# A change to a kernel

A Trainium2 kernel in Tile. Each change is traced through the code before it is run; then its result is given, and at the end why.

## The inputs

From the reference program:

~~~python
D_MODEL = 1024
BATCH = 1
SEQ = 256
DEPTH = 1
D_A = D_MODEL // 2
GMLP_GROUPS = 4
GMLP_CHUNK = 128
D_B = D_MODEL // 2
CONV_WIDTH = 31
HEAD_DIM = 64
N_HEADS = D_MODEL // 128
D_C = N_HEADS * HEAD_DIM
MOBA_BLOCK = 256
MOBA_TOPK = 3
Q_CHUNK = 128
N_BRANCH = 3
D_BRANCH = 512
W_IN_COLS = 3 * D_A + 3 * D_B + 4 * D_C + N_BRANCH * D_MODEL
ALPHA = (2 * DEPTH) ** 0.25
BETA = (8 * DEPTH) ** -0.25
LN_EPS = 1e-5
kernel_name = "hybrid_gmlp_conformer_moba_deepnorm"
_first_inputs = setup_inputs
_narrow_inputs = setup_inputs
_drawn_inputs = setup_inputs
def setup_inputs(seed: int = 0) -> dict:
    key = jax.random.key(seed)
    ks = jax.random.split(key, 16)
    f32 = jnp.float32
    cg_t = GMLP_CHUNK
    return {
        "x": jax.random.normal(ks[0], (BATCH, SEQ, D_MODEL), f32),
        "w_in": jax.random.normal(ks[1], (DEPTH, D_MODEL, W_IN_COLS), f32) * D_MODEL ** -0.5,
        "sg_w": jax.random.normal(ks[2], (DEPTH, GMLP_GROUPS, cg_t, cg_t), f32) * cg_t ** -0.5,
        "sg_b": 1.0 + 0.01 * jax.random.normal(ks[3], (DEPTH, GMLP_GROUPS, cg_t), f32),
        "v_ln_g": 1.0 + 0.02 * jax.random.normal(ks[4], (DEPTH, D_A), f32),
        "v_ln_b": 0.02 * jax.random.normal(ks[5], (DEPTH, D_A), f32),
        "conv_w": jax.random.normal(ks[6], (DEPTH, CONV_WIDTH, D_B), f32) * CONV_WIDTH ** -0.5,
        "conv_b": 0.02 * jax.random.normal(ks[7], (DEPTH, D_B), f32),
        "cv_ln_g": 1.0 + 0.02 * jax.random.normal(ks[8], (DEPTH, D_B), f32),
        "cv_ln_b": 0.02 * jax.random.normal(ks[9], (DEPTH, D_B), f32),
        "w_branch": jax.random.normal(ks[10], (DEPTH, N_BRANCH, D_BRANCH, D_MODEL), f32) * (D_BRANCH ** -0.5) * BETA,
        "w_out": jax.random.normal(ks[11], (DEPTH, D_MODEL, D_MODEL), f32) * (D_MODEL ** -0.5) * BETA,
        "ln_g": 1.0 + 0.02 * jax.random.normal(ks[12], (DEPTH, D_MODEL), f32),
        "ln_b": 0.02 * jax.random.normal(ks[13], (DEPTH, D_MODEL), f32),
    }
def setup_inputs(seed=0):
    import zlib
    import numpy as np
    out = dict(_first_inputs(seed))
    spreads = {}
    factors = {'sg_b': 8.0,
     'v_ln_g': 8.0,
     'v_ln_b': 8.0,
     'conv_b': 8.0,
     'cv_ln_g': 8.0,
     'cv_ln_b': 8.0,
     'ln_g': 2.886,
     'ln_b': 2.747}
    for name, (base, spread) in spreads.items():
        noise = np.random.default_rng([zlib.crc32(name.encode()), seed]).standard_normal(out[name].shape)
        drawn = base * np.exp(spread * noise) if base else spread * noise
        out[name] = jnp.asarray(drawn.astype(out[name].dtype))
    for name, factor in factors.items():
        out[name] = (out[name] * factor).astype(out[name].dtype)
    return out
def setup_inputs(seed=0):
    out = dict(_narrow_inputs(seed))
    wider = {'sg_b': 12.0,
     'v_ln_g': 9.47,
     'v_ln_b': 8.46,
     'cv_ln_g': 8.6,
     'cv_ln_b': 8.63,
     'ln_g': 3.24,
     'ln_b': 3.25}
    for name, times in wider.items():
        mean = out[name].mean()
        out[name] = (mean + times * (out[name] - mean)).astype(out[name].dtype)
    return out
def setup_inputs(seed=0):
    import zlib
    import numpy as np
    out = dict(_drawn_inputs(seed))
    spreads = {}
    factors = {}
    for name, (base, spread) in spreads.items():
        noise = np.random.default_rng([zlib.crc32(name.encode()), seed]).standard_normal(out[name].shape)
        drawn = base * np.exp(spread * noise) if base else spread * noise
        out[name] = jnp.asarray(drawn.astype(out[name].dtype))
    for name, factor in factors.items():
        out[name] = (out[name] * factor).astype(out[name].dtype)
    return out
~~~

## The kernel

This version passes the check below.

~~~python
from contextlib import ExitStack
import concourse.bass as bass
import concourse.tile as tile
from concourse import mybir
from concourse.masks import make_identity
from concourse._compat import with_exitstack
F32 = mybir.dt.float32
F32R = mybir.dt.float32r
BF16 = mybir.dt.bfloat16
AF = mybir.ActivationFunctionType
ALU = mybir.AluOpType
AX = mybir.AxisListType
P = 128
S = 256
D = 1024
KD = D // P
DA = 512
G = 4
H = 8
HD = 64
TAPS = 31
NCH = 4
EPS = 1e-5
ALPHA = 2.0 ** 0.25
BIG = 3.0e38
DIST = 384
WARM = 14
STORES = ((0, 448), (448, 800), (800, 1024))
CONV = 3
SPLITS = {2: 4, 3: 4, 4: 2, 38: 2, 39: 2, 40: 4, 41: 4}
A_U, A_V, A_G, B_VAL, B_GLU, B_G, C_Q, C_K, C_V, C_G, MERGE = [DA * i for i in range(11)]
PLAN = [
    ("tok", "a_v", A_V), ("ch", "c_q", C_Q), ("ch", "c_k", C_K), ("ch", "b_glu", B_GLU),
    ("ch", "b_val", B_VAL), ("tok", "c_v", C_V), ("tok", "a_u", A_U), ("tok", "a_g", A_G),
    ("ch", "c_g", C_G), ("ch", "b_g", B_G),
    ("tok", "m0a", MERGE), ("tok", "m0b", MERGE + 512), ("br", "br0", 0),
    ("tok", "m2a", MERGE + 2 * D), ("tok", "m2b", MERGE + 2 * D + 512), ("br", "br2", 2),
    ("tok", "m1a", MERGE + D), ("tok", "m1b", MERGE + D + 512), ("br", "br1", 1),
    ("out", "out", 0), ("out", "out", 512),
]
NW = 2 * len(PLAN)
def lay_out_weights(np, w_in, w_branch, w_out):
    parts = []
    for kind, _, c in PLAN:
        for half in range(2):
            if kind == "tok":
                a = w_in[512 * half:512 * (half + 1), c:c + 512].reshape(4, P, 1, 512)
            elif kind == "ch":
                a = w_in[:, c + 256 * half:c + 256 * (half + 1)].reshape(8, P, 2, P)
            elif kind == "br":
                a = w_branch[c][:, 512 * half:512 * (half + 1)].reshape(4, P, 1, 512)
            else:
                a = w_out[512 * half:512 * (half + 1), c:c + 512].reshape(4, P, 1, 512)
            parts.append(a.transpose(1, 2, 0, 3).reshape(P, 2048))
    return np.stack(parts)
@with_exitstack
def hybrid_kernel(ctx: ExitStack, tc: tile.TileContext, xt, x, wts, sgw, chan, rows, out):
    nc = tc.nc
    const = ctx.enter_context(tc.tile_pool(name="const", bufs=1))
    wp = ctx.enter_context(tc.tile_pool(name="wp", bufs=4))
    big = ctx.enter_context(tc.tile_pool(name="big", bufs=17))
    work = ctx.enter_context(tc.tile_pool(name="work", bufs=2))
    mm_ps = ctx.enter_context(tc.tile_pool(name="mm_ps", bufs=4, space=bass.MemoryType.PSUM))
    aux_ps = ctx.enter_context(tc.tile_pool(name="aux_ps", bufs=4, space=bass.MemoryType.PSUM))
    def one(shape, name, dt=F32):
        return const.tile(shape, dt, name=name)
    def four(shape, name, dt=F32):
        return big.tile([P, *shape], dt, name=name, tag="four")
    def steps(n, pieces):
        return [slice(n // pieces * i, n // pieces * (i + 1)) for i in range(pieces)]
    def split(hi, lo, src):
        nc.scalar.copy(hi, src)
        nc.vector.tensor_tensor(lo, src, hi.bitcast(F32), op=ALU.subtract)
    def mm3(o, s, m, start, stop):
        nc.tensor.matmul(o, s[0], m[0], start=start, stop=False)
        nc.tensor.matmul(o, s[0], m[1], start=False, stop=False)
        nc.tensor.matmul(o, s[1], m[0], start=False, stop=stop)
    xh = [four([4, S], f"xh{n}", F32R) for n in range(2)]
    xl = [four([4, S], f"xl{n}", F32R) for n in range(2)]
    raws, his, los = {}, {}, {}
    def load(i, pieces=1):
        raws[i] = wp.tile([P, 2048], F32, name="raw", bufs=5)
        for w in steps(2048, pieces):
            nc.sync.dma_start(raws[i][:, w], wts[i][:, w])
    def split_w(i, pieces=1):
        his[i] = wp.tile([P, 2048], F32R, name="hi")
        los[i] = wp.tile([P, 2048], F32R, name="lo")
        for w in steps(2048, pieces):
            split(his[i][:, w], los[i][:, w], raws[i][:, w])
    idle = one([P, S], "idle", BF16)
    nc.vector.memset(idle, 0.0)
    spare = aux_ps.tile([P, 512], F32, name="aux")
    for _ in range(WARM):
        nc.tensor.matmul(spare[:, 0:S], idle[:, 0:P], idle, start=True, stop=True)
    xr = [four([4, S], f"xr{n}") for n in range(2)]
    for i in range(2):
        raws[i] = wp.tile([P, 2048], F32, name="raw", bufs=5)
        his[i] = wp.tile([P, 2048], F32R, name="hi")
        los[i] = wp.tile([P, 2048], F32R, name="lo")
    for k in range(KD):
        q, kk = divmod(k, 4)
        nc.sync.dma_start(xr[q][:, kk], xt[:, k])
        for n in steps(512, 2 if k == 0 else 1):
            w = slice(512 * kk + n.start, 512 * kk + n.stop)
            nc.sync.dma_start(raws[q][:, w], wts[q][:, w])
    load(2, 2)
    for k in range(KD):
        q, kk = divmod(k, 4)
        with tc.manual_schedule(engines={mybir.EngineType.Activation, mybir.EngineType.DVE}):
            split(xh[q][:, kk], xl[q][:, kk], xr[q][:, kk])
            for n in steps(512, 2 if k == 0 else 1):
                w = slice(512 * kk + n.start, 512 * kk + n.stop)
                split(his[q][:, w], los[q][:, w], raws[q][:, w])
    load(3, 2)
    ident = one([P, P], "ident")
    make_identity(nc, ident)
    ch = one([P, NCH, TAPS + 4], "ch")
    sg_raw = one([P, G, P], "sg_raw")
    vec = four([2, DA], "vec")
    vg, vb = vec[:, 0], vec[:, 1]
    nhalf = one([P, 2], "nhalf")
    nc.gpsimd.memset(nhalf, -0.5)
    ones = one([P, P], "ones")
    nc.gpsimd.memset(ones, 1.0 / DA)
    dist = one([P, DIST], "dist")
    nc.gpsimd.iota(dist[:, 0:P], pattern=[[-1, P]], base=0, channel_multiplier=1,
                   allow_small_or_imprecise_dtypes=True)
    nc.gpsimd.iota(dist[:, P:], pattern=[[-1, S]], base=P, channel_multiplier=1,
                   allow_small_or_imprecise_dtypes=True)
    nc.gpsimd.affine_select(out=dist[:, 0:P], in_=dist[:, 0:P], compare_op=ALU.is_ge, fill=BIG,
                            base=0, pattern=[[-1, P]], channel_multiplier=1)
    nc.gpsimd.affine_select(out=dist[:, P:], in_=dist[:, P:], compare_op=ALU.is_ge, fill=BIG,
                            base=P, pattern=[[-1, S]], channel_multiplier=1)
    glu = one([P, NCH, TAPS - 1 + S], "glu")
    nc.gpsimd.memset(glu[:, :, 0:TAPS - 1], 0.0)
    def load_vec():
        nc.sync.dma_start(vec.rearrange("p a d -> p (a d)"), rows[0:1024].partition_broadcast(P))
    def more_loads():
        nc.sync.dma_start(ch, chan)
        nc.sync.dma_start(sg_raw, sgw)
        nc.gpsimd.affine_select(out=sg_raw, in_=sg_raw, compare_op=ALU.is_ge, fill=0.0, base=0,
                                pattern=[[0, G], [1, P]], channel_multiplier=-1)
    def rstd_of(var, name):
        n = var.shape[1]
        ve = work.tile([P, n], F32, name=name + "e")
        nc.vector.tensor_scalar(ve, var, EPS, None, op0=ALU.add)
        r = work.tile([P, n], F32, name=name)
        nc.gpsimd.tensor_tensor(r, ve, nhalf[:, 0:n], op=ALU.pow)
        return r
    def layer_norm_rows(dst, src, mean, rstd, g, b):
        nc.vector.scalar_tensor_tensor(dst, src, mean, g, op0=ALU.subtract, op1=ALU.mult)
        nc.vector.scalar_tensor_tensor(dst, dst, rstd, b, op0=ALU.mult, op1=ALU.add)
    def gemm_tok(i, cons, mid):
        pts = [mm_ps.tile([P, 512], F32, name="mm") for _ in range(2)]
        for k in range(KD):
            q, kk = divmod(k, 4)
            for n in steps(512, 2 if (i, k) == (0, 0) else 1):
                cols = slice(512 * kk + n.start, 512 * kk + n.stop)
                w = (his[i + q][:, cols], los[i + q][:, cols])
                for t in range(2):
                    mm3(pts[t][:, n], tuple(z[q][:, kk, P * t:P * (t + 1)] for z in (xh, xl)), w,
                        k == 0 and n.start == 0, k == KD - 1)
            if k == 3:
                mid()
        for t in range(2):
            cons(t, pts[t])
    def gemm_ch(i):
        pt = mm_ps.tile([P, 2, S], F32, name="mm")
        for c in range(2):
            for k in range(KD):
                cols = slice(P * (KD * c + k), P * (KD * c + k + 1))
                mm3(pt[:, c], (his[i][:, cols], los[i][:, cols]),
                    (xh[k // 4][:, k % 4], xl[k // 4][:, k % 4]), k == 0, k == KD - 1)
        return pt
    vn = four([2, DA], "vn")
    ya = four([2, DA], "ya")
    def use_a_v(t, pt):
        st = work.tile([P, 6], F32, name="st")
        nc.vector.bn_stats(st, pt)
        mv = work.tile([P, 2], F32, name="mv")
        nc.vector.bn_aggr(mv, st)
        r = rstd_of(mv[:, 1:2], "vr")
        layer_norm_rows(vn[:, t], pt, mv[:, 0:1], r, vg, vb)
    def spatial(t):
        pz = aux_ps.tile([P, G, P], F32, name="aux")
        for g in range(G):
            nc.tensor.matmul(pz[:, g], sg_raw[:, g], vn[:, t, P * g:P * (g + 1)], start=True, stop=True)
        nc.vector.tensor_tensor(ya[:, t].rearrange("p (g c) -> p g c", g=G), pz,
                                ch[:, :, TAPS + 3, None].to_broadcast([P, G, P]), op=ALU.add)
    sig = four([NCH, S], "sig")
    cv = four([NCH, S], "cv")
    def use_b_glu(h):
        def cons(pt):
            nc.scalar.activation(sig[:, 2 * h:2 * h + 2], pt, AF.Sigmoid)
        return cons
    def use_b_val(h):
        def cons(pt):
            nc.vector.tensor_tensor(glu[:, 2 * h:2 * h + 2, TAPS - 1:], pt, sig[:, 2 * h:2 * h + 2],
                                    op=ALU.mult)
        return cons
    def conv(j):
        for c in range(NCH):
            src = glu[:, c, j:j + S]
            w = ch[:, c, j:j + 1]
            if j == 0:
                nc.vector.tensor_scalar(cv[:, c], src, w, ch[:, c, TAPS:TAPS + 1], op0=ALU.mult,
                                        op1=ALU.add)
            else:
                nc.vector.scalar_tensor_tensor(cv[:, c], src, w, cv[:, c], op0=ALU.mult, op1=ALU.add)
    taps = iter(range(TAPS))
    def convs(n):
        for _, j in zip(range(n), taps):
            conv(j)
    yh, yl = {}, {}
    gate_b, gate_c = four([NCH, S], "gate_b"), four([NCH, S], "gate_c")
    def new_y(n):
        yh[n], yl[n] = four([NCH, S], f"yh{n}", F32R), four([NCH, S], f"yl{n}", F32R)
    def over_channels(src, name):
        a = work.tile([P, 2, S], F32, name=name + "a", bufs=1)
        nc.gpsimd.tensor_tensor(a, src[:, 0:2], src[:, 2:4], op=ALU.add)
        b = work.tile([P, S], F32, name=name + "b", bufs=1)
        nc.gpsimd.tensor_tensor(b, a[:, 0], a[:, 1], op=ALU.add)
        return b
    sums = {}
    def conv_mean():
        convs(TAPS)
        sums[0] = over_channels(cv, "cs")
    def conv_centre():
        pm = aux_ps.tile([P, 512], F32, name="aux")
        nc.tensor.matmul(pm[:, 0:S], ones, sums[0], start=True, stop=True)
        nc.vector.tensor_tensor(cv, cv, pm[:, None, 0:S].to_broadcast([P, NCH, S]), op=ALU.subtract)
        sq = four([NCH, S], "sq")
        nc.scalar.activation(sq, cv, AF.Square)
        sums[1] = over_channels(sq, "cs")
    def conv_var():
        pv = aux_ps.tile([P, 512], F32, name="aux")
        for t in range(2):
            nc.tensor.matmul(pv[:, 2 * t:2 * t + 2], sums[1][:, P * t:P * (t + 1)], ones[:, 0:2],
                             start=True, stop=True)
        sums[2] = rstd_of(pv[:, 0:4:2], "br")
    def conv_scale():
        pr = aux_ps.tile([P, 512], F32, name="aux")
        for t in range(2):
            nc.tensor.transpose(pr[:, P * t:P * (t + 1)], sums[2][:, t:t + 1].to_broadcast([P, P]),
                                ident)
        nc.vector.tensor_tensor(cv, cv, pr[:, None, 0:S].to_broadcast([P, NCH, S]), op=ALU.mult)
    def conv_gate():
        for c in range(NCH):
            nc.scalar.activation(cv[:, c], cv[:, c], AF.Silu, bias=ch[:, c, TAPS + 2:TAPS + 3],
                                 scale=ch[:, c, TAPS + 1:TAPS + 2])
        y = four([NCH, S], "y1")
        nc.vector.tensor_tensor(y, cv, gate_b, op=ALU.mult)
        new_y(1)
        split(yh[1], yl[1], y)
    qs, kd, kl = ([four([NCH, S], f"{n}{r}", F32R) for r in range(2)] for n in ("qs", "kd", "kl"))
    own = (slice(0, HD), slice(HD, P))
    for r in range(2):
        nc.gpsimd.memset(kl[r][own[1 - r]].bitcast(F32), 0.0)
    v = four([2, DA], "v")
    def use_q(h):
        def cons(pt):
            c = slice(2 * h, 2 * h + 2)
            for r in range(2):
                d, e = own[r], own[1 - r]
                nc.scalar.mul(qs[r][d, c], pt[d], HD ** -0.5)
                nc.vector.scalar_tensor_tensor(qs[r][e, c], pt[d], HD ** -0.5,
                                               qs[r][d, c].bitcast(F32), op0=ALU.mult,
                                               op1=ALU.subtract)
        return cons
    def use_k(h):
        def cons(pt):
            c = slice(2 * h, 2 * h + 2)
            for r in range(2):
                d, e = own[r], own[1 - r]
                split(kd[r][d, c], kl[r][d, c], pt[d])
                nc.scalar.copy(kd[r][e, c], pt[d])
        return cons
    def use_v(t, pt):
        nc.scalar.copy(v[:, t], pt)
    lg = [four([2, DIST], f"lg{j}") for j in range(H // 2)]
    nmax, tot, inv = (one([P, 2, H], n) for n in ("nmax", "tot", "inv"))
    parts = (slice(0, P), slice(P, DIST))
    def scores(j):
        pq = [aux_ps.tile([P, 512], F32, name="aux") for _ in range(2)]
        for r in range(2):
            for t in range(2):
                keys, ts = slice(0, P * (t + 1)), slice(P * t, P * (t + 1))
                nc.tensor.matmul(pq[r][:, parts[t]], qs[r][:, j, ts], kd[r][:, j, keys], start=True,
                                 stop=False)
                nc.tensor.matmul(pq[r][:, parts[t]], qs[r][:, j, ts], kl[r][:, j, keys], start=False,
                                 stop=True)
        for r in range(2):
            nc.vector.scalar_tensor_tensor(lg[j][:, r], dist, -(2.0 ** -(2 * j + r + 1.0)),
                                           pq[r][:, 0:DIST], op0=ALU.mult, op1=ALU.add)
    def softmax(j):
        hs = slice(2 * j, 2 * j + 2)
        for t in range(2):
            nc.vector.tensor_reduce(nmax[:, t, hs], lg[j][:, :, parts[t]], axis=AX.X, op=ALU.max,
                                    negate=True)
        for r in range(2):
            h = 2 * j + r
            for t in range(2):
                e = lg[j][:, r, parts[t]]
                nc.scalar.activation(e, e, AF.Exp, bias=nmax[:, t, h:h + 1],
                                     accum_out=tot[:, t, h:h + 1])
        nc.vector.reciprocal(inv[:, :, hs], tot[:, :, hs])
        for r in range(2):
            for t in range(2):
                e = lg[j][:, r, parts[t]]
                nc.scalar.mul(e, e, inv[:, t, 2 * j + r:2 * j + r + 1])
    att, turned = {}, {}
    def turn(j):
        for r in range(2):
            pt = aux_ps.tile([P, 512], F32, name="aux")
            for b in range(3):
                nc.tensor.transpose(pt[:, P * b:P * (b + 1)], lg[j][:, r, P * b:P * (b + 1)], ident)
            turned[r] = work.tile([P, DIST], F32, name="turned")
            nc.scalar.copy(turned[r], pt[:, 0:DIST])
    def values(j):
        if j % 2 == 0:
            att[j // 2] = aux_ps.tile([P, 2, S], F32, name="aux")
        for b, (keys, q) in enumerate(((0, slice(0, S)), (1, slice(P, S)))):
            for r in range(2):
                d = HD * (2 * j + r)
                w = turned[r][:, 0:S] if b == 0 else turned[r][:, S:]
                nc.tensor.matmul(att[j // 2][HD * r:HD * (r + 1), j % 2, q], v[:, keys, d:d + HD], w,
                                 start=b == 0, stop=b == 1)
        if j % 2 == 1:
            h = j // 2
            if h == 0:
                new_y(2)
            c = slice(2 * h, 2 * h + 2)
            y = work.tile([P, 2, S], F32, name="y")
            nc.vector.tensor_tensor(y, gate_c[:, c], att[h], op=ALU.mult)
            split(yh[2][:, c], yl[2][:, c], y)
    def use_a_u(t, pt):
        nc.vector.tensor_tensor(ya[:, t], ya[:, t], pt, op=ALU.mult)
    def use_a_g(t, pt):
        gate = work.tile([P, DA], F32, name="ga")
        nc.scalar.activation(gate, pt, AF.Silu)
        nc.vector.tensor_tensor(ya[:, t], ya[:, t], gate, op=ALU.mult)
    def turn_split(dst, t, src):
        pt = aux_ps.tile([P, NCH, P], F32, name="aux")
        for c in range(NCH):
            nc.tensor.transpose(pt[:, c], src[:, P * c:P * (c + 1)], ident)
        split(*(z[:, :, P * t:P * (t + 1)] for z in dst), pt)
    def turn_a(t):
        if t == 0:
            new_y(0)
        turn_split((yh[0], yl[0]), t, ya[:, t])
    def use_gate(gate):
        def for_half(h):
            return lambda pt: nc.scalar.activation(gate[:, 2 * h:2 * h + 2], pt, AF.Silu)
        return for_half
    gates, mixed, mth, mtl, xres, res = {}, {}, {}, {}, {}, {}
    def use_merge(n):
        def cons(t, pt):
            if t == 0:
                gates[n] = four([2, 512], "gate")
            nc.scalar.activation(gates[n][:, t], pt, AF.Sigmoid)
        return cons
    def branch(i, n):
        first, last = n == 0, n == 1
        for t in range(2):
            for half in range(2):
                pt = mm_ps.tile([P, 512], F32, name="mm")
                for c in range(NCH):
                    a = tuple(z[n][:, c, P * t:P * (t + 1)] for z in (yh, yl))
                    cols = slice(512 * c, 512 * (c + 1))
                    mm3(pt, a, (his[i + half][:, cols], los[i + half][:, cols]), c == 0, c == NCH - 1)
                if first and half == 0:
                    mixed[t] = four([D], f"mixed{t}")
                m, g = mixed[t][:, 512 * half:512 * (half + 1)], gates[half][:, t]
                if first:
                    nc.vector.tensor_tensor(m, g, pt, op=ALU.mult)
                else:
                    nc.vector.tensor_tensor(g, g, pt, op=ALU.mult)
                    nc.vector.tensor_tensor(m, m, g, op=ALU.add)
                if last and (t, half) != (0, 0):
                    turn_mixed(*((0, 0) if t == 0 else (half, 1 - half)))
    def turn_mixed(t, half):
        if t == 0:
            mth[half], mtl[half] = (four([NCH, S], f"mt{w}{half}", F32R) for w in "hl")
        turn_split((mth[half], mtl[half]), t, mixed[t][:, 512 * half:512 * (half + 1)])
    fin = one([P, 2, 4, 6], "fin")
    fvec = {}
    def late_loads():
        for t in range(2):
            xres[t] = four([D], f"xres{t}")
            nc.sync.dma_start(xres[t], x[P * t:P * (t + 1)])
        for n in range(2):
            fvec[n] = four([D], f"fvec{n}")
            r0 = 1024 + D * n
            nc.sync.dma_start(fvec[n], rows[r0:r0 + D].partition_broadcast(P))
    def out_part(i, t, c0, cols, n):
        pt = mm_ps.tile([P, 512], F32, name="mm")
        for k in range(KD):
            q, kk = divmod(k, 4)
            w0 = 512 * kk + c0 % 512
            w = (his[i + q][:, w0:w0 + cols], los[i + q][:, w0:w0 + cols])
            mm3(pt[:, 0:cols], tuple(z[q][:, kk, P * t:P * (t + 1)] for z in (mth, mtl)), w, k == 0,
                k == KD - 1)
        if c0 == 0:
            res[t] = four([D], f"res{t}")
        r = res[t][:, c0:c0 + cols]
        nc.vector.scalar_tensor_tensor(r, xres[t][:, c0:c0 + cols], ALPHA, pt[:, 0:cols],
                                       op0=ALU.mult, op1=ALU.add)
        nc.vector.bn_stats(fin[:, t, n], r)
    def finish(t, n):
        r = res[t]
        mv = work.tile([P, 2], F32, name="mv")
        nc.vector.bn_aggr(mv, fin[:, t, 0:n].rearrange("p a b -> p (a b)"))
        mean, rs = mv[:, 0:1], rstd_of(mv[:, 1:2], "vr")
        g, b = fvec[0], fvec[1]
        nc.vector.scalar_tensor_tensor(r, r, mean, g, op0=ALU.subtract, op1=ALU.mult)
        for n, (c0, c1) in enumerate(STORES):
            c = slice(c0, c1)
            nc.vector.scalar_tensor_tensor(r[:, c], r[:, c], rs, b[:, c], op0=ALU.mult, op1=ALU.add)
            (nc.scalar if n == 1 else nc.sync).dma_start(out[P * t:P * (t + 1), c], r[:, c])
    def output(i):
        out_part(i, 0, 0, 512, 0)
        turn_mixed(1, 1)
        out_part(i + 2, 0, 512, 512, 1)
        finish(0, 2)
        out_part(i, 1, 0, 512, 0)
        out_part(i + 2, 1, 512, 256, 1)
        out_part(i + 2, 1, 768, 256, 2)
        finish(1, 3)
    def at(f, *args):
        return lambda: f(*args)
    AFTER = {
        "a_v": ([load_vec], []), "c_q": ([more_loads], []),
        "b_glu": ([], [at(scores, 0), at(scores, 1), at(softmax, 0), at(softmax, 1)]),
        "b_val": ([at(scores, 2), at(scores, 3), at(softmax, 2), at(softmax, 3)], []),
        "c_v": ([at(spatial, 0)], [at(spatial, 1)]),
        "c_g": ([at(turn, 0)], [at(turn_a, 0), at(values, 0), at(turn, 1)]),
        "b_g": ([at(turn_a, 1), at(values, 1), at(turn, 2)], [at(values, 2), at(turn, 3)]),
        "m0a": ([at(values, 3)], []),
        "m2a": ([conv_mean], []), "m2b": ([conv_centre], [conv_var]),
        "br2": ([], [conv_scale, conv_gate]),
        "m1b": ([], [late_loads]),
    }
    USE = {"a_v": use_a_v, "b_glu": use_b_glu, "b_val": use_b_val, "c_q": use_q, "c_k": use_k,
           "c_v": use_v, "a_u": use_a_u, "a_g": use_a_g, "c_g": use_gate(gate_c),
           "b_g": use_gate(gate_b)}
    def prefetch(i):
        if 3 < i + 3 < NW:
            load(i + 3)
        if i + 2 < NW:
            split_w(i + 2, SPLITS.get(i + 2, 1))
    for b, (kind, name, c) in enumerate(PLAN):
        i = 2 * b
        def after(half):
            for f in AFTER.get(name, ((), ()))[half]:
                f()
            if b >= 5:
                convs(CONV)
        if kind == "ch":
            for h in range(2):
                prefetch(i + h)
                USE[name](h)(gemm_ch(i + h))
                after(h)
        else:
            prefetch(i)
            prefetch(i + 1)
            if kind == "tok":
                gemm_tok(i, USE[name] if name in USE else use_merge("ab".index(name[2])), at(after, 0))
            elif kind == "br":
                branch(i, c)
            elif c:
                output(i - 2)
            after(1)
def kernel(**inputs):
    import numpy as _np
    import concourse.bacc as _bacc
    import concourse.tile as _tile
    from concourse import mybir as _mybir
    from concourse.bass_utils import run_bass_kernel_spmd as _run
    a = {k: _np.asarray(v) for k, v in inputs.items()}
    x = a["x"].reshape(S, D)
    chan = _np.concatenate([a["conv_w"][0], a["conv_b"], a["cv_ln_g"], a["cv_ln_b"],
                            a["sg_b"].reshape(1, DA)], axis=0)
    arrays = {
        "xt": x.T.reshape(KD, P, S).transpose(1, 0, 2),
        "x": x,
        "wts": lay_out_weights(_np, a["w_in"][0], a["w_branch"][0], a["w_out"][0]),
        "sgw": a["sg_w"][0].transpose(2, 0, 1),
        "chan": chan.reshape(TAPS + 4, NCH, P).transpose(2, 1, 0),
        "rows": _np.concatenate([a["v_ln_g"][0], a["v_ln_b"][0], a["ln_g"][0], a["ln_b"][0]]),
    }
    arrays = {f"in_{k}_dram": _np.ascontiguousarray(v) for k, v in arrays.items()}
    nc = _bacc.Bacc("TRN2", target_bir_lowering=False, num_devices=1)
    args = [nc.dram_tensor(k, v.shape, _mybir.dt.from_np(v.dtype), kind="ExternalInput").ap()
            for k, v in arrays.items()]
    out = nc.dram_tensor("out_0_dram", (S, D), F32, kind="ExternalOutput").ap()
    with _tile.TileContext(nc, schedule_with_timeline_sim=True) as tc:
        hybrid_kernel(tc, *args, out)
    r = _run(nc, [arrays], core_ids=[0])
    return r.results[0]["out_0_dram"].reshape(1, S, D)
~~~

## The check

Each version is built for the chip and then run in the instruction-level simulator with its race detector on. The run must end, and the outputs must be finite and agree with the reference within bounds. A version can fail by a data race, a semaphore race, a deadlock, NaN or inf, wrong values, a read of memory that it has not written, or a refusal by the build. The simulator fills memory that was never written with NaN and refuses most reads of bytes that still belong to an earlier tile. Tile gives a tile its slot at its first write; tiles of one tag take their slots in the order in which the code first writes them, while other ready work may be reordered; a deadlock over slots is found when the kernel is built.

## Change 1, to the kernel above

~~~diff
--- before.py
+++ after.py
@@ -24,14 +24,14 @@
 ALPHA = 2.0 ** 0.25
 BIG = 3.0e38
 DIST = 384
-WARM = 14
+WARM = 18
 STORES = ((0, 448), (448, 800), (800, 1024))
 CONV = 3
-SPLITS = {2: 4, 3: 4, 4: 2, 38: 2, 39: 2, 40: 4, 41: 4}
+SPLITS = {4: 4, 5: 2, 38: 2, 39: 2, 40: 4, 41: 4}
 A_U, A_V, A_G, B_VAL, B_GLU, B_G, C_Q, C_K, C_V, C_G, MERGE = [DA * i for i in range(11)]
 PLAN = [
-    ("tok", "a_v", A_V), ("ch", "c_q", C_Q), ("ch", "c_k", C_K), ("ch", "b_glu", B_GLU),
-    ("ch", "b_val", B_VAL), ("tok", "c_v", C_V), ("tok", "a_u", A_U), ("tok", "a_g", A_G),
+    ("two", "a_v", (A_V, C_V)), ("two", "c_v", None), ("ch", "c_q", C_Q), ("ch", "c_k", C_K),
+    ("ch", "b_glu", B_GLU), ("ch", "b_val", B_VAL), ("tok", "a_u", A_U), ("tok", "a_g", A_G),
     ("ch", "c_g", C_G), ("ch", "b_g", B_G),
     ("tok", "m0a", MERGE), ("tok", "m0b", MERGE + 512), ("br", "br0", 0),
     ("tok", "m2a", MERGE + 2 * D), ("tok", "m2b", MERGE + 2 * D + 512), ("br", "br2", 2),
@@ -42,6 +42,11 @@
 def lay_out_weights(np, w_in, w_branch, w_out):
     parts = []
     for kind, _, c in PLAN:
+        if kind == "two":
+            if c is not None:
+                a = np.concatenate([w_in[:, n:n + 512] for n in c], axis=1).reshape(4, 2, P, D)
+                parts += list(a.transpose(0, 2, 1, 3).reshape(4, P, 2048))
+            continue
         for half in range(2):
             if kind == "tok":
                 a = w_in[512 * half:512 * (half + 1), c:c + 512].reshape(4, P, 1, 512)
@@ -93,25 +98,27 @@
     for _ in range(WARM):
         nc.tensor.matmul(spare[:, 0:S], idle[:, 0:P], idle, start=True, stop=True)
     xr = [four([4, S], f"xr{n}") for n in range(2)]
-    for i in range(2):
+    for i in range(4):
         raws[i] = wp.tile([P, 2048], F32, name="raw", bufs=5)
         his[i] = wp.tile([P, 2048], F32R, name="hi")
         los[i] = wp.tile([P, 2048], F32R, name="lo")
+    X_LOADS = {0: slice(0, 1), 1: slice(1, 4), 4: slice(4, 8)}
     for k in range(KD):
-        q, kk = divmod(k, 4)
-        nc.sync.dma_start(xr[q][:, kk], xt[:, k])
-        for n in steps(512, 2 if k == 0 else 1):
-            w = slice(512 * kk + n.start, 512 * kk + n.stop)
+        q, kk = divmod(k, 2)
+        if k in X_LOADS:
+            c = X_LOADS[k]
+            nc.sync.dma_start(xr[k // 4][:, c.start % 4:(c.stop - 1) % 4 + 1], xt[:, c])
+        for n in steps(D, 2 if k == 0 else 1):
+            w = slice(D * kk + n.start, D * kk + n.stop)
             nc.sync.dma_start(raws[q][:, w], wts[q][:, w])
-    load(2, 2)
     for k in range(KD):
-        q, kk = divmod(k, 4)
+        q, kk = divmod(k, 2)
         with tc.manual_schedule(engines={mybir.EngineType.Activation, mybir.EngineType.DVE}):
-            split(xh[q][:, kk], xl[q][:, kk], xr[q][:, kk])
-            for n in steps(512, 2 if k == 0 else 1):
-                w = slice(512 * kk + n.start, 512 * kk + n.stop)
+            split(xh[k // 4][:, k % 4], xl[k // 4][:, k % 4], xr[k // 4][:, k % 4])
+            for n in steps(D, 2):
+                w = slice(D * kk + n.start, D * kk + n.stop)
                 split(his[q][:, w], los[q][:, w], raws[q][:, w])
-    load(3, 2)
+    load(4, 2)
     ident = one([P, P], "ident")
     make_identity(nc, ident)
     ch = one([P, NCH, TAPS + 4], "ch")
@@ -154,16 +161,30 @@
         pts = [mm_ps.tile([P, 512], F32, name="mm") for _ in range(2)]
         for k in range(KD):
             q, kk = divmod(k, 4)
-            for n in steps(512, 2 if (i, k) == (0, 0) else 1):
-                cols = slice(512 * kk + n.start, 512 * kk + n.stop)
-                w = (his[i + q][:, cols], los[i + q][:, cols])
-                for t in range(2):
-                    mm3(pts[t][:, n], tuple(z[q][:, kk, P * t:P * (t + 1)] for z in (xh, xl)), w,
-                        k == 0 and n.start == 0, k == KD - 1)
+            cols = slice(512 * kk, 512 * (kk + 1))
+            w = (his[i + q][:, cols], los[i + q][:, cols])
+            for t in range(2):
+                mm3(pts[t], tuple(z[q][:, kk, P * t:P * (t + 1)] for z in (xh, xl)), w, k == 0,
+                    k == KD - 1)
             if k == 3:
                 mid()
         for t in range(2):
             cons(t, pts[t])
+    def gemm_two(cons, before):
+        pts = [[mm_ps.tile([P, 512], F32, name="mm") for _ in range(2)] for _ in range(2)]
+        for k in range(KD):
+            q, kk = divmod(k, 2)
+            if kk == 0:
+                before(q)
+            for n in range(2):
+                cols = slice(D * kk + 512 * n, D * kk + 512 * (n + 1))
+                w = (his[q][:, cols], los[q][:, cols])
+                for t in range(2):
+                    x = tuple(z[k // 4][:, k % 4, P * t:P * (t + 1)] for z in (xh, xl))
+                    mm3(pts[n][t], x, w, k == 0, k == KD - 1)
+        for n in range(2):
+            for t in range(2):
+                cons[n](t, pts[n][t])
     def gemm_ch(i):
         pt = mm_ps.tile([P, 2, S], F32, name="mm")
         for c in range(2):
@@ -429,10 +450,9 @@
     def at(f, *args):
         return lambda: f(*args)
     AFTER = {
-        "a_v": ([load_vec], []), "c_q": ([more_loads], []),
+        "c_q": ([more_loads], []), "c_k": ([at(spatial, 0)], [at(spatial, 1)]),
         "b_glu": ([], [at(scores, 0), at(scores, 1), at(softmax, 0), at(softmax, 1)]),
         "b_val": ([at(scores, 2), at(scores, 3), at(softmax, 2), at(softmax, 3)], []),
-        "c_v": ([at(spatial, 0)], [at(spatial, 1)]),
         "c_g": ([at(turn, 0)], [at(turn_a, 0), at(values, 0), at(turn, 1)]),
         "b_g": ([at(turn_a, 1), at(values, 1), at(turn, 2)], [at(values, 2), at(turn, 3)]),
         "m0a": ([at(values, 3)], []),
@@ -444,18 +464,23 @@
            "c_v": use_v, "a_u": use_a_u, "a_g": use_a_g, "c_g": use_gate(gate_c),
            "b_g": use_gate(gate_b)}
     def prefetch(i):
-        if 3 < i + 3 < NW:
+        if 4 < i + 3 < NW:
             load(i + 3)
-        if i + 2 < NW:
+        if 4 <= i + 2 < NW:
             split_w(i + 2, SPLITS.get(i + 2, 1))
     for b, (kind, name, c) in enumerate(PLAN):
         i = 2 * b
         def after(half):
             for f in AFTER.get(name, ((), ()))[half]:
                 f()
-            if b >= 5:
+            if b >= 6:
                 convs(CONV)
-        if kind == "ch":
+        if name == "a_v":
+            gemm_two((use_a_v, use_v), prefetch)
+            load_vec()
+        elif name == "c_v":
+            pass
+        elif kind == "ch":
             for h in range(2):
                 prefetch(i + h)
                 USE[name](h)(gemm_ch(i + h))
~~~

### Trace

1. The hunks, in order.
   - Constants: `WARM` becomes 18. `SPLITS` is rekeyed. `PLAN` starts with two "two" entries, and c_v moves from sixth place to second.
   - `lay_out_weights`: blocks 0..3 hold A_V and C_V columns side by side.
   - Start: four raw/hi/lo tiles of `wp` are written, `X_LOADS` groups the xt transfers, the splits use 1024-wide rows, and `load(4, 2)` replaces loads 2 and 3.
   - `gemm_tok` loses its first-trip halving. The new `gemm_two` uses four `mm` banks.
   - `AFTER`: the a_v entry with `load_vec` goes, and both `spatial` calls move to c_k.
   - `prefetch` bounds change, the taps start at `b >= 6`, and the main loop calls `gemm_two((use_a_v, use_v), prefetch)` and then `load_vec()`.

2. Does the number of weight blocks still match NW? `PLAN` still has 21 entries, so NW = 42. The "two" pair appends 4 blocks and the other 19 entries append 2 each, giving 42. The reshape (4, 2, P, D) puts input row 256q + 128kk + p at block q, partition p, columns D*kk onward. Columns 0..511 of that row are A_V and 512..1023 are C_V. `gemm_two` reads `D * kk + 512 * n` with k = 2q + kk, which is the same layout.

3. Is all of xr written? At k=0, c = 0:1 gives xr[0][:, 0:1]. At k=1, c = 1:4 gives start 1 and stop 3%4+1 = 4. At k=4, c = 4:8 gives start 0 and stop 7%4+1 = 4, in xr[1]. The xt slices have matching sizes 1, 3 and 4. The splits for k=0..7 read xr[k // 4][:, k % 4], all covered. For the weights, k=0 loads two halves and k=7 loads q=3, columns 1024:2048, so all four raw tiles are complete and his/los are filled in the same ranges.

4. Do the weight rings hold? raw has 5 slots: blocks 0..3 and then 4. `before(0)` and `before(1)` do nothing, since i+3 is 3 and 4, and i+2 is 2 and 3. `before(2)` at k=4 issues load(5), reusing block 0's raw slot, and `split_w(4)`, reusing hi/lo slot 0. The matmuls reading his[0] came at k=0 and 1, so the reuse waits only on earlier work. `before(3)` at k=6 loads 6 and splits 5 into slot 1, whose readers were k=2 and 3. At c_q, i=4, `prefetch(4)` loads 7 and splits 6; at i=5 it loads 8 and splits 7. The middle and last trips follow the old distance, and i=39 splits 41. No block is skipped.

5. Do four open accumulation groups clash in PSUM? Each pts tile is [P, 512] F32, 2048 bytes, one bank, and `mm` has four slots. Each group's first matmul has start=True at k=0 only. The PSUM page of the Trainium skill says such a matmul clears the bits of its own bank, so interleaving the four banks does not harm a sum. The next user, c_q's `mm` tile, waits until `use_a_v` or `use_v` has finished reading one of the four banks. The 18 warm matmuls touch only `spare`, in `aux`. The simplified `gemm_tok` starts each bank at k == 0 with its full width, so it is sound too.

6. Do moved consumers find their inputs? `use_v` writes v with `nc.scalar.copy(v[:, t], pt)` from PSUM to SBUF, a legal access, and values read v much later. `spatial` needs sg_raw and ch, written by `more_loads` after the first c_q half, and vn, written by `use_a_v`. Both stand before c_k. `use_a_u` reads ya after `spatial`. The 31 taps start from b = 6, after b_val has filled glu, and conv_mean drains the remainder.

7. Is the `four` ring short because v comes earlier? When lg3 is first written, the holders are xh and xl (4), kl, qs and kd (6), v, ya, sig and lg0..lg3 (4), which is 17 of 17. xr has been released, and vn is last read by `spatial` in c_k, before b_glu. Once the matmuls of scores(3) finish, the six q/k tiles free. The queue order shows no cycle here.

8. Who writes vec before the first read? The only writer is `nc.sync.dma_start(vec.rearrange(...), rows[0:1024].partition_broadcast(P))` in `load_vec`. Formerly AFTER["a_v"][0] ran it as `mid()` when k == 3 inside `gemm_tok`, ahead of `cons`. That entry is gone. In `gemm_two` the consumers run inside the function, after k = 7: `cons[n](t, pts[n][t])` with n = 0, t = 0 calls `use_a_v`, which calls `layer_norm_rows(vn[:, t], pt, mv[:, 0:1], r, vg, vb)`. That emits `scalar_tensor_tensor(dst, src, mean, g, ...)` with g = vec[:, 0], followed by the one with b = vec[:, 1]. The same happens for t = 1. Only after the function returns does the main loop run `load_vec()`.

9. Could dependency tracking put the DMA in front of these reads? Dependencies follow the code's order, and with the read first the later DMA must wait for the read as a write after read. Nothing makes the Vector reads wait for it. No memset or other write touches vec. The hook `before` passed to `gemm_two` is `prefetch`, which only loads weights. At the four reads vec has had no first write and so has no contents of its own; its bytes would be unwritten or an earlier tile's.

10. Weighing. The layouts, rings, banks and moved v hold. The read of `vg` and `vb` ahead of `load_vec` is certain on every schedule and comes early, in the first layer norm. The forecast is a failure as a read of memory not yet written. A refusal at build time over the slotless tile, or NaN as the first symptom, is less likely.

Verdict before the run: it reads memory that it has not written, or goes out of bounds (chance of passing: 3 in 100).

### Result

The version read memory that it had not written, or went out of bounds.

~~~text
RuntimeError: Attempt to read data for sbuf tensor vec_206 (id: 29) accessed memory that's uninitialized
~~~

## Trying a fix

Step 8 found this fault: `vec_206` in the message is the tile `vec`, read by `use_a_v` inside `gemm_two` before `load_vec()`. The DMA must stand ahead of `gemm_two`; calling it immediately before needs no new hook.

~~~diff
--- before.py
+++ after.py
@@ -477,6 +477,6 @@
                 convs(CONV)
         if name == "a_v":
+            load_vec()
             gemm_two((use_a_v, use_v), prefetch)
-            load_vec()
         elif name == "c_v":
             pass
~~~

The DMA fills both halves of `vec` before the four reads, which now wait for it as read after write. In the `four` ring `vec` becomes the ninth tile, after six x tiles and two `kl`, so it meets a free slot of 17 and is released after the first layer norms. The later count of 17 at `lg3` is unchanged. The remaining risk is a second fault behind the early stop, which the layouts, rings and banks do not suggest. Chance of passing: 92 in 100.

The patched version passed the check.

The pass confirms the order of `load_vec()` and the reads, and the patch cures the fault without giving up any part of the change. "The DMA must stand ahead of `gemm_two`" is too strict: it has to stand ahead of the four reads, and the `before` hook inside `gemm_two` could also have issued it. The patched version was not run on a chip. The layouts, rings and banks were tested only together.

## Why change 1 failed

The rule that decides the case is that Tile takes dependencies from the order of the code. It is not among the rules printed under the check, but step 9 rests on it and the passing patch bears it out, since only the place of `load_vec()` changed. Before the change, `mid()` at k == 3 kept the writer ahead of the consumers.

A chip would be harmed too: the gain and bias of the first layer norm would be whatever bytes the slot held, and those values flow through `vn` and `ya` to the output (not run).

The trace in hindsight. The forecast was right, by the true cause. Step 8 decided it, and step 9 rightly closed the escape by which the scheduler might have put the DMA first.

One detail of step 6 is false: `conv_mean` has no remainder to drain. From b = 6 each call of `after` asks for three taps, so the ten calls from a_u to m0a run 30 and the first half of m0b runs the last, before m2a. This does not touch the forecast. Recounted: 4 + 38 = 42 weight blocks, four `mm` banks, and 17 of 17 holders of `four` when lg3 is first written.

The pass of the patched version shows that the check accepts the block layout, the weight rings, the four banks and the moved `spatial` calls together. Step 10's doubt about a refusal by the build or NaN as the first symptom is settled by the failing run's message, which is a read of uninitialised memory.

To carry over. When a change moves consumers into a new function or drops a hook that ran part-way through a loop, list each write that the hook issued or that the moved reads need, and check that it still stands in the code before the first read. Here that write was the load of the layer norm's gain and bias tile.
